# Two-layer conditioned transformer trunk with token mixers and gated feed-forward blocks

A Trainium2 kernel in Tile, and a series of changes to it. Each change is traced through the code, then its result is given.

The kernel runs two layers over 512 tokens of width 1024, each a token mixer followed by a gated feed-forward block, with shifts, scales and gates computed from the condition `c`. Most weights arrive by DMA in `raw` and `ada` tiles, and most matmul operands are split into F32R high and low parts so that three matmuls stand for one float32 product. `ffn` builds the gated activations, partly by a seven-product block scheme, and then sums 22 row blocks of `w2` into eight open PSUM banks while a side generator accumulates later condition vectors. Most working tiles share the 52-slot tag `s` of `heap`, and all PSUM banks share the 8-slot tag `b` of `pp`. The scheduler adds the semaphores, while `manual_schedule` keeps the PE in code order throughout, and ACT, DVE and Pool as well in the main part of `ffn`.

## The inputs

The reference program's inputs, by name, type and shape:

~~~text
x: float32 [1, 512, 1024]
c: float32 [1, 1024]
positions: int32 [1, 512]
ada_w: float32 [2, 1024, 6144]
ada_b: float32 [2, 6144]
mix_norm: float32 [2, 1024]
ffn_norm: float32 [2, 1024]
ffn_w1: float32 [2, 1024, 5632]
ffn_w2: float32 [2, 2816, 1024]
ab_w_in: float32 [1, 1024, 3672]
gla_gate_up: float32 [1, 16, 256]
gla_gate_b: float32 [1, 256]
gla_out_norm: float32 [1, 128]
dsa_q_norm: float32 [1, 128]
dsa_k_norm: float32 [1, 128]
ab_w_out: float32 [1, 1024, 1024]
cd_w_in: float32 [1, 1024, 2048]
pool_w: float32 [1, 4, 128, 128]
pool_scale: float32 [1, 512]
sb_q_norm: float32 [1, 128]
sb_k_norm: float32 [1, 128]
cd_w_out: float32 [1, 1024, 1024]
~~~

## The kernel

This version passes the check below. Parts that the changes do not touch are left out, as marked.

~~~python
import math
import numpy as np
import concourse.bass as bass
import concourse.tile as tile
from concourse import mybir
from concourse._compat import with_exitstack
F32 = mybir.dt.float32
F32R = mybir.dt.float32r
BF16 = mybir.dt.bfloat16
I32 = mybir.dt.int32
AF = mybir.ActivationFunctionType
ALU = mybir.AluOpType
PSUM = bass.MemoryType.PSUM
P = 128
T = 512
D = 1024
KD = D // P
NTB = T // P
FF = 2816
NF = FF // P
EPS = 1e-6
NEG = -1e30
FLOOR = -3e38
TAKEN = -3.3e38
TAKEN_TH = -3.2e38
HEAP = 52
EXPLN = "natural_log_exp_and_others"
KC = {}
def _consts():
    parts = []
    def add(name, a):
        a = np.broadcast_to(np.asarray(a, np.float32), (P, np.asarray(a).shape[-1]))
        KC[name] = (sum(q.shape[1] for q in parts), a.shape[1])
        parts.append(a)
# ... lines 35 to 53 left out
_KC = _consts()
_KA = ("ident", "ones", "addmask", "topmask", "gmask", "strict", "tri")
@with_exitstack
def trunk(ctx, tc, x, c, positions, ada_w, ada_b, ffn_w1, ffn_w2, ab_w_in, gla_gate_up,
# ... lines 58 to 60 left out
    V = nc.vector
    G = nc.gpsimd
    mm = nc.tensor.matmul
    const = ctx.enter_context(tc.tile_pool(name="const", bufs=1))
    rawp = ctx.enter_context(tc.tile_pool(name="rawp", bufs=2))
    adap = ctx.enter_context(tc.tile_pool(name="adap", bufs=2))
    wp = ctx.enter_context(tc.tile_pool(name="wp", bufs=4))
    hp = ctx.enter_context(tc.tile_pool(name="hp", bufs=4))
    gatep = ctx.enter_context(tc.tile_pool(name="gatep", bufs=1))
    heap = ctx.enter_context(tc.tile_pool(name="heap", bufs=HEAP))
    tiny = ctx.enter_context(tc.tile_pool(name="tiny", bufs=8))
    pp = ctx.enter_context(tc.tile_pool(name="pp", bufs=8, space=PSUM))
    ET = mybir.EngineType
    MANUAL = {ET.PE, ET.Activation, ET.DVE, ET.Pool}
    ctx.enter_context(tc.manual_schedule(engines={ET.PE}))
    uid = [0]
    def nm(s):
        uid[0] += 1
        return f"{s}_{uid[0]}"
    def slot(dt=F32, w=512, name="s"):
        return heap.tile([P, w], dt, tag="s", name=nm(name))
    def bank(name="b"):
        return pp.tile([P, 512], F32, tag="b", name=nm(name))
    def small(w=1, name="t"):
        return tiny.tile([P, w], F32, tag=f"t{w}", name=nm(name))
    def ada_tile():
        return adap.tile([P, 1024], F32, tag="ada", name=nm("ada"))
    def raw_tile():
        return rawp.tile([P, 2048], F32, tag="raw", name=nm("raw"))
    def whl(w=1024):
        return (wp.tile([P, w], F32R, tag="whi", name=nm("whi")),
                wp.tile([P, w], F32R, tag="wlo", name=nm("wlo")))
    lo_eng = [nc.vector]
    def split(hi, lo, src):
        act(hi, src, AF.Copy)
        lo_eng[0].tensor_tensor(lo, src, hi, op=ALU.subtract)
    def mm3(ps, ah, al, bh, bl, first, last):
        mm(ps, ah, bh, start=first, stop=False)
        mm(ps, ah, bl, start=False, stop=False)
        mm(ps, al, bh, start=False, stop=last)
    def mm3_late(ps, ops):
        n = len(ops)
        for i, (ah, al, bh, bl, w_is_a) in enumerate(ops):
            mm(ps, ah, bh, start=i == 0, stop=False)
            mm(ps, *((ah, bl) if w_is_a else (al, bh)), start=False, stop=False)
        for i, (ah, al, bh, bl, w_is_a) in enumerate(ops):
            mm(ps, *((al, bh) if w_is_a else (ah, bl)), start=False, stop=i == n - 1)
    cond = const.tile([P, 8], F32, name="cond")
    craw = const.tile([P, 8], F32, name="craw")
    nc.scalar.dma_start(craw, c[0].rearrange("(p j) -> p j", j=8))
    cond2 = const.tile([P, 16], F32, name="cond2")
    kt = const.tile([P, kc.shape[1]], F32, name="kt")
    K0 = 2 * P + 66
    nc.scalar.dma_start(kt[:, 0:K0], kc[:, 0:K0])
    prmT = const.tile([P, P + 9], F32, name="prmT")
    nc.scalar.dma_start(prmT, prm)
    prm2T = prmT[:, P:P + 9]
    def K(name):
        o, w = KC[name]
        return kt[:, o:o + w]
    ident = K("ident")
    ones = K("ones")
    idle = const.tile([P, 512], BF16, name="idle")
    G.memset(idle, 0.0)
    nhalf = const.tile([P, 8], F32, name="nhalf")
    G.memset(nhalf, -0.5)
    act(cond, craw, AF.Silu)
    condz = const.tile([P, 8, 32], F32, name="condz")
    G.memset(condz, 0.0)
    V.tensor_copy(condz[:, :, 0:1], cond.unsqueeze(2))
    craw2 = const.tile([P, 16], F32, name="craw2")
    for r in (0, 64):
        nc.gpsimd.dma_start(craw2[r:r + 64], c[0].rearrange("(p j) -> p j", j=16))
    act(cond2, craw2, AF.Silu)
    xh = [[None, None] for _ in range(NTB)]
    def load_x(eng):
        for tb in range(NTB):
            for n in range(2):
                xh[tb][n] = slot(name="x")
                eng.dma_start(xh[tb][n], x[0, tb * P:(tb + 1) * P, n * 512:(n + 1) * 512])
    posi = const.tile([P, NTB], I32, name="posi")
    posr = slot(I32, name="posr")
    gup = const.tile([P, 256], F32, name="gup")
# ... lines 144 to 146 left out
    adaT = const.tile([P, 2, 48], F32, name="adaT")
    amul = const.tile([P, 2, 2, 8], F32, name="amul")
    C1, C2, C3 = 6.25, 17.0 / 512.0, -1.7817820414e-5
    MAGIC = 12582912.0
    LIM = 3.1415925
# ... lines 152 to 154 left out
        V.tensor_scalar(k, ang, 1.0 / (2 * math.pi), MAGIC, ALU.mult, ALU.add)
        yield
        V.tensor_scalar(k, k, -MAGIC, None, ALU.add)
        yield
        for cc in (C1, C2, C3):
            V.scalar_tensor_tensor(ang, k, -cc, ang, ALU.mult, ALU.add)
            yield
        V.tensor_scalar(ang, ang, LIM, -LIM, ALU.min, ALU.max)
        act(sin_out, ang, AF.Sin)
        act(k, ang, AF.Abs)
        act(cos_out, k, AF.Sin, bias=K("halfpi"), scale=-1.0)
        yield
    def ada_mm(ps, rows, j0, j1):
        for j in range(j0, j1):
            g = j % 4
            mm(ps[32 * g:32 * g + 32, :], condz[:, j, :], rows[j], start=j < 4, stop=j >= 4)
    def ada_strip(l, s, acc2, lag):
        src = ada_w[l].rearrange("(p j) n -> p j n", j=8)
        for n in range(2):
            acc = slot(name="acc")
            for q in range(2):
                c0 = s * D + n * 512 + q * 256
                rows = []
                for h in range(2):
                    rt = ada_tile().rearrange("p (j n) -> p j n", j=4)
                    tc.keep_in_program_order(nc.sync.dma_start(rt, src[:, 4 * h:4 * h + 4, c0:c0 + 256]))
                    rows += [rt[:, j] for j in range(4)]
                for _ in range(lag):
                    yield
                ps = bank("ad")
                ada_mm(ps[:, 0:256], rows, 0, 8)
                act(acc[:, q * 256:(q + 1) * 256], ps[:, 0:256], AF.Copy)
            acc2.append(acc)
    def ada_cols(l, s, acc2):
        ps = bank("ac")
        for k in range(8):
            mm(ps[:, k:k + 1], acc2[k // 4][:, (k % 4) * P:(k % 4 + 1) * P], ones[:, 0:1],
               start=True, stop=True)
        V.tensor_tensor(adaT[:, l, s * 8:s * 8 + 8], ps[:, 0:8],
                        prmT[:, l * 48 + s * 8:l * 48 + s * 8 + 8], op=ALU.add)
    def ada_amul(l, which):
        V.scalar_tensor_tensor(amul[:, l, which, :], adaT[:, l, 8 + 24 * which:16 + 24 * which], 1.0,
                               prmT[:, 96 + 16 * which + l * 8:104 + 16 * which + l * 8],
                               ALU.add, ALU.mult)
    def ada_acc(dst, rt, col, first):
        r3 = rt.rearrange("p (j n) -> p j n", j=2)
        for j in range(2):
            if first and j == 0:
                V.tensor_scalar(dst, r3[:, j], col(j), None, ALU.mult)
            else:
                V.scalar_tensor_tensor(dst, r3[:, j], col(j), dst, ALU.mult, ALU.add)
    def ada_vec(l, s, acc2):
        src = ada_w[l].rearrange("(p j) n -> p j n", j=8)
        for n in range(2):
            c0 = s * D + n * 512
            acc = slot(name="acc")
            b = slot(w=512, name="abrow")
            nc.scalar.dma_start(b[0:1], ada_b[l:l + 1, c0:c0 + 512])
            for q in range(4):
                rt = ada_tile()
                tc.keep_in_program_order(nc.sync.dma_start(
                    rt.rearrange("p (j n) -> p j n", j=2), src[:, 2 * q:2 * q + 2, c0:c0 + 512]))
                yield
                ada_acc(acc, rt, lambda j: cond[:, 2 * q + j:2 * q + j + 1], q == 0)
            V.tensor_tensor(acc[0:1], acc[0:1], b[0:1], op=ALU.add)
            hi, lo = slot(F32R, name="acchi"), slot(F32R, name="acclo")
            V.tensor_copy(hi, acc)
            V.tensor_tensor(lo, acc, hi, op=ALU.subtract)
            acc2.append((hi, lo))
    def ada_pair(l, s0, acc2):
        src = ada_w[l].rearrange("(p j) n -> p j n", j=16)
        for n in range(2):
            dst = slot(name="acc")
            acc2.append(dst)
            for q in range(8):
                rt = ada_tile()
                r3 = rt.rearrange("p (j n) -> p j n", j=2)
                for v in range(2):
                    c0 = (s0 + v) * D + n * 512
                    tc.keep_in_program_order(nc.sync.dma_start(
                        r3[64 * v:64 * v + 64], src[:, 2 * q:2 * q + 2, c0:c0 + 512]))
                yield
                ada_acc(dst, rt, lambda j: cond2[:, 2 * q + j:2 * q + j + 1], q == 0)
    def pair_fin(l, s0, acc2):
        ps = bank("ac")
        for k in range(8):
            mm(ps[:, 2 * k:2 * k + 2], acc2[k // 4][:, (k % 4) * P:(k % 4 + 1) * P], K("sel"),
               start=True, stop=True)
        at = slice(s0 * 8, s0 * 8 + 16)
        V.tensor_tensor(adaT[:, l, at].rearrange("p (v k) -> p k v", v=2),
                        ps[:, 0:16].rearrange("p (k v) -> p k v", v=2),
                        prmT[:, l * 48 + s0 * 8:l * 48 + s0 * 8 + 16].rearrange("p (v k) -> p k v", v=2),
                        op=ALU.add)
        ada_amul(l, s0 // 3)
    def ada_fin(l, s, acc2):
        ada_cols(l, s, acc2)
        if s in (1, 4):
            ada_amul(l, s // 3)
    def gate_bcast(acc2):
        g = gatep.tile([P, D], F32, tag="g", name=nm("gate"))
        for n in range(2):
            ps = bank("gb")
            for i in range(2):
                mm(ps, onesr, acc2[n][i], start=i == 0, stop=i == 1)
            act(g[:, n * 512:(n + 1) * 512], ps, AF.Copy)
        return g
    def rstd(dst, src, n, inv):
        G.tensor_scalar(dst, src, inv, EPS, ALU.mult, ALU.add)
        G.tensor_tensor(dst, dst, nhalf[:, 0:n], op=ALU.pow)
    def norm_tb(tb):
        ss = small(2, "ss")
        for n in range(2):
            junk = slot(BF16, name="junk")
            act(junk, xh[tb][n], AF.Square, accum_out=ss[:, n:n + 1])
        r = small(1, "r")
        G.tensor_tensor(r, ss[:, 0:1], ss[:, 1:2], op=ALU.add)
        rstd(r, r, 1, 1.0 / D)
        xn = [slot(name="xn"), slot(name="xn")]
        for n in range(2):
            V.tensor_scalar(xn[n], xh[tb][n], r, None, ALU.mult)
        return xn
    class H:
        pass
    def new_h():
        h = H()
        h.hi = [hp.tile([P, 2, T], F32R, tag="hhi", name=nm("hhi")) for _ in range(4)]
        h.lo = [hp.tile([P, 2, T], F32R, tag="hlo", name=nm("hlo")) for _ in range(4)]
        h.f = {}
        return h
    def h_k(h, l, which, xns, k, t0, hi_act):
        w = P * len(xns)
        tp = bank("tp")
        for i, xn in enumerate(xns):
            nc.tensor.transpose(tp[:, i * P:(i + 1) * P], xn[k // 4][:, (k % 4) * P:(k % 4 + 1) * P], ident)
        if which:
            if k % 2 == 0:
                h.f[k // 2, t0 // 256] = slot(name="hf").rearrange("p (k t) -> p k t", k=2)
            h32 = h.f[k // 2, t0 // 256][:, k % 2]
        else:
            h32 = slot(w=w, name="h32")
        act(h32, tp[:, 0:w], AF.Identity, scale=amul[:, l, which, k:k + 1],
            bias=adaT[:, l, which * 24 + k:which * 24 + k + 1])
        hi = h.hi[k // 2][:, k % 2, t0:t0 + w]
        lo = h.lo[k // 2][:, k % 2, t0:t0 + w]
        if hi_act:
            act(hi, h32, AF.Copy)
        else:
            V.tensor_copy(hi, h32)
        V.tensor_tensor(lo, h32, hi, op=ALU.subtract)
    def hT(h, k, a, b):
        return h.hi[k // 2][:, k % 2, a:b], h.lo[k // 2][:, k % 2, a:b]
    def load_cols(w, c0, n):
        rt = raw_tile()
        r3 = rt[:, 0:8 * n].rearrange("p (k n) -> p k n", k=8)
        nc.sync.dma_start(r3, w.rearrange("(k p) n -> p k n", p=P)[:, :, c0:c0 + n])
        return r3
    def cols_tile(r3, j):
        hi, lo = whl()
        h3 = hi.rearrange("p (k n) -> p k n", k=8)
        l3 = lo.rearrange("p (k n) -> p k n", k=8)
        split(h3, l3, r3[:, :, j * P:(j + 1) * P])
        return h3, l3
    def load_rows(w, k0, nk, c0, n):
        rt = raw_tile()
        r3 = rt[:, 0:nk * n].rearrange("p (k n) -> p k n", k=nk)
        nc.sync.dma_start(r3, w[k0 * P:(k0 + nk) * P, c0:c0 + n].rearrange("(k p) n -> p k n", p=P))
        return r3
    def f1(ps, w3, h, a, b, M=P, late=False):
        if late:
            mm3_late(ps, [(w3[0][:, k, 0:M], w3[1][:, k, 0:M]) + hT(h, k, a, b) + (True,) for k in range(KD)])
            return
        for k in range(KD):
            hh, hl = hT(h, k, a, b)
            mm3(ps, w3[0][:, k, 0:M], w3[1][:, k, 0:M], hh, hl, k == 0, k == KD - 1)
    def f1_pair(w, c0, h):
        r3 = load_cols(w, c0, 256)
        res = []
        for j in range(2):
# ... lines 333 to 336 left out
            yield ps
    def f2_weights(w, c0):
        ws = []
        for q in range(2):
            r3 = load_rows(w, 4 * q, 4, c0, 512)
            for j in range(2):
                hi, lo = whl()
                split(hi.rearrange("p (k n) -> p k n", k=2), lo.rearrange("p (k n) -> p k n", k=2),
                      r3[:, 2 * j:2 * j + 2, :])
                ws.append((hi, lo))
        return ws
    def f2_mm(ps, ws, h, tb, k0, k1):
        for k in range(k0, k1):
            hh, hl = hT(h, k, tb * P, (tb + 1) * P)
            hi, lo = ws[k // 2]
            s = slice((k % 2) * 512, (k % 2 + 1) * 512)
            mm3(ps, hh, hl, hi[:, s], lo[:, s], k == 0, k == KD - 1)
    def f2(w, c0, h, done):
        ws = f2_weights(w, c0)
        for half in range(2):
# ... lines 357 to 365 left out
    class Pend:
        def __init__(self, lag):
            self.q, self.n, self.lag = [], 0, lag
        def add(self, fn):
            self.q.append((self.n + self.lag, fn))
        def step(self):
            self.n += 1
            while self.q and self.q[0][0] <= self.n:
                self.q.pop(0)[1]()
        def over(self, g):
            for _ in g:
                self.step()
                yield
    def residual(tb, n, ps, g):
        tmp = slot(name="res")
        V.tensor_tensor(tmp, ps, g[:, n * 512:(n + 1) * 512], op=ALU.mult)
        V.tensor_tensor(xh[tb][n], xh[tb][n], tmp, op=ALU.add)
    def out_weights(w, half):
        ws = []
        for q in range(2):
            r3 = load_rows(w, 4 * half + 2 * q, 2, 0, D)
            for j in range(2):
                hi, lo = whl()
                split(hi, lo, r3[:, j, :])
                ws.append((hi, lo))
        return ws
    def out_mm(ws, mix, tb, n):
        ps = bank("op")
        for k in range(4):
            s = slice(n * 512, (n + 1) * 512)
            mh, ml = mix.at(k, tb)
            mm3(ps, mh, ml, ws[k][0][:, s], ws[k][1][:, s], k == 0, k == 3)
        return ps
    class Mix:
        def __init__(self, by_tb):
            self.by_tb = by_tb
            self.t = [None] * 4
        def put(self, i):
            if self.t[i] is None:
                self.t[i] = (slot(F32R, name="mixhi"), slot(F32R, name="mixlo"))
            return self.t[i]
        def at(self, k, tb):
            i, j = (tb, k) if self.by_tb else (k, tb)
            return tuple(q[:, j * P:(j + 1) * P] for q in self.t[i])
    def run(main, *sides, keep=()):
        live = [iter(g) for g in sides]
        for _ in main:
            live = [g for g in live if next(g, "end") != "end"]
            for g in keep:
                next(g, None)
        while live:
            live = [g for g in live if next(g, "end") != "end"]
    def delay(g, n):
        for _ in range(n):
            yield
        yield from g
    def times(g, n):
        g = iter(g)
        while True:
            for _ in range(n):
                if next(g, "end") == "end":
                    return
            yield
    def chain(*gens):
        for g in gens:
            yield from g
# ... lines 432 to 453 left out
    def st_w(k):
        wt = slot(name="w0a"), slot(w=112, name="w0b")
        nc.sync.dma_start(wt[0], w0[k * P:(k + 1) * P, 0:512])
        nc.sync.dma_start(wt[1], w0[k * P:(k + 1) * P, 512:624])
        ws0[k] = wt
# ... lines 459 to 469 left out
    def warm(n):
        for _ in range(n):
            mm(wbank, idle[:, 0:P], idle, start=True, stop=True)
    def st_row(s_, n):
        ps = bank("ad")
        ada_mm(ps, rows[s_, n], 0, 8)
        acc = slot(name="acc")
        act(acc, ps, AF.Copy)
        return acc
# ... lines 479 to 490 left out
    def st_tp1(tp, k, tb):
        nc.tensor.transpose(tp[:, tb * P:(tb + 1) * P], xn0[tb][k // 4][:, (k % 4) * P:(k % 4 + 1) * P], ident)
    def st_tp(k):
        tp = bank("tp")
        for tb in range(NTB):
            st_tp1(tp, k, tb)
        return tp
    def st_h(k, tp):
        h32 = slot(name="h32")
        act(h32, tp, AF.Identity, scale=amul[:, 0, 0, k:k + 1], bias=adaT[:, 0, k:k + 1])
        hh, hl = hT(h0, k, 0, T)
        V.tensor_copy(hh, h32)
        V.tensor_tensor(hl, h32, hh, op=ALU.subtract)
    def st_w_split(k):
        wa, wb = ws0[k]
        whi, wlo = whl()
        act(whi[:, 0:512], wa, AF.Copy)
        act(whi[:, 512:624], wb, AF.Copy)
        V.tensor_tensor(wlo[:, 0:512], wa, whi[:, 0:512], op=ALU.subtract)
        V.tensor_tensor(wlo[:, 512:624], wb, whi[:, 512:624], op=ALU.subtract)
        return whi, wlo
# ... lines 512 to 527 left out
    posf = const.tile([P, NTB], F32, name="posf")
# ... lines 529 to 579 left out
    onesr = const.tile([P, P], F32R, name="onesr")
# ... lines 581 to 585 left out
    iw = const.tile([P, NTB, 8], F32, name="iw")
# ... lines 587 to 600 left out
    def iq_split(i):
        t = iqr[i]
        for e in range(2):
            a, b = slice(64 * e, 64 * e + 64), slice(64 - 64 * e, 128 - 64 * e)
            s2 = slot(F32R, name="iqs")
            act(s2[a], t[a], AF.Copy)
            V.tensor_tensor(s2[b], t[a], s2[a], op=ALU.subtract)
            iqs.append(s2)
    def small_stuff():
# ... lines 610 to 661 left out
        for p in range(2):
            e2 = slot(name="ge2")
            dec = const.tile([P, 8], F32, name=nm("gdec"))
# ... lines 665 to 734 left out
    def rot_tables(norm):
# ... lines 736 to 750 left out
        return Cx, Sx
    def head_rstd(raw, dst):
        ss = small(4, "hss")
        for hh in range(4):
            junk = slot(BF16, w=P, name="junk")
            act(junk, raw[:, hh * P:(hh + 1) * P], AF.Square, accum_out=ss[:, hh:hh + 1])
        rstd(dst, ss, 4, 1.0 / P)
    def qk_rope(tabs, is_q, outs, pend):
        Cx, Sx = tabs
        def done(tb, ps):
# ... lines 761 to 776 left out
            if is_q:
                ns = const.tile([P, 8], F32, name=nm("qsc"))
# ... lines 779 to 796 left out
    def in_dsa():
        dq["q"] = [slot(name="dqT") for _ in range(4)]
        dq["k"] = [slot(name="dkT") for _ in range(4)]
        dq["v"] = [slot(name="dv") for _ in range(NTB)]
        pend = Pend(3)
        yield from f2(w_ab, 2064, h0, qk_rope(rot_tables(dsa_k_norm), False, ("head", dq["k"]), pend))
        yield from pend.over(f2(w_ab, 1552, h0, qk_rope(rot_tables(dsa_q_norm), True, ("tb", dq["q"]), pend)))
        yield from pend.over(f2(w_ab, 2576, h0, lambda tb, ps: act(dq["v"][tb], ps, AF.Copy)))
# ... lines 805 to 854 left out
        def sA(tb):
            ab = [bank("at"), bank("at")]
            for p in range(2):
                for e in range(2):
                    mm(ab[e][:, p * P:(p + 1) * P], gq[("kp", p)][64 * e:64 * e + 64, tb * P:(tb + 1) * P],
                       gq[("qp", p)][64 * e:64 * e + 64, tb * P:(tb + 1) * P], start=True, stop=True)
            for e in range(2):
                V.copy_predicated(att[tb % 2][:, e * 256:(e + 1) * 256], K("gmask").bitcast(I32), ab[e][:, 0:256])
# ... lines 863 to 912 left out
    def dsa():
# ... lines 914 to 928 left out
        def s1b(u):
            t, sm_, rs = stt[u]
            V.reciprocal(rs, sm_)
            V.tensor_scalar(t, t, rs, None, ALU.mult)
            stt[u] = t
# ... lines 934 to 953 left out
        LA, LB = 3, 5
# ... lines 955 to 971 left out
    def late_x():
        load_x(nc.sync)
        for n in range(2):
            gb0.append(slot(name="gb0"))
            nc.sync.dma_start(gb0[n], ada_b[0, 2 * D + n * 512:2 * D + (n + 1) * 512].partition_broadcast(P))
        yield
# ... lines 978 to 981 left out
    g = gatep.tile([P, D], F32, tag="g", name=nm("gate"))
# ... lines 983 to 986 left out
    def outproj_first(w, half, mix, g):
        ws = out_weights(w, half)
        for tb in range(NTB):
            for n in range(2):
                ps = out_mm(ws, mix, tb, n)
                residual(tb, n, ps, g)
                yield
# ... lines 994 to 1003 left out
    for _ in op:
        pass
    def boundary(ws, mix, g, l, which, nxt):
        h = new_h()
        xa = []
        for tb in range(3):
            for n in range(2):
                residual(tb, n, out_mm(ws, mix, tb, n), g)
            if tb < 2:
                xa.append(norm_tb(tb))
        for n in range(2):
            for k in range(4 * n, 4 * n + 4):
                h_k(h, l, which, xa, k, 0, False)
            residual(3, n, out_mm(ws, mix, 3, n), g)
        return tail(h, l, which, nxt)
    def tail(h, l, which, nxt):
        xb = [norm_tb(2), norm_tb(3)]
        it = nxt(h)
        next(it)
        next(it)
        next(it)
        for k in range(8):
            h_k(h, l, which, xb, k, 256, False)
        for _ in it:
            pass
        return h
    def ffn_first(l):
        w1 = ffn_w1[l]
        def nxt(h):
            rg = load_cols(w1, 0, 256)
            ru = load_cols(w1, FF, 256)
            pss = []
            for i in range(2):
                for r3 in (rg, ru):
                    w3 = cols_tile(r3, i)
                    ps = bank("f1")
                    f1(ps[:, 0:256], w3, h, 0, 256, late=True)
                    pss.append((ps, w3))
                    yield
            for ps, w3 in pss:
                f1(ps[:, 256:512], w3, h, 256, 512)
            h.first = [p_ for p_, _ in pss]
            yield
        return nxt
    NP = 4
    NQ = (NF - NP) // 2
    def ffn(l, h, g, side2=(), last=False, nxt=None):
        w1, w2 = ffn_w1[l], ffn_w2[l]
        gt = {}
        def glu(i, pg, pu):
            s = slot(name="silu")
            act(s, pg, AF.Silu)
            gt[i] = slot(name="g")
            V.tensor_tensor(gt[i], s, pu, op=ALU.mult)
        for i in range(2):
            glu(i, h.first[2 * i], h.first[2 * i + 1])
        acc = [[None, None] for _ in range(NTB)]
        gs = [None] * NF
        def gsplit(src):
            ghi, glo = slot(F32R, name="ghi"), slot(F32R, name="glo")
            split(ghi, glo, src)
            return ghi, glo
        def kt_load(i):
            kt.r3 = load_rows(w2, i, 2, 0, D)
        def kt(i):
            if i % 2 == 0 and i:
                kt_load(i)
            hi, lo = whl()
            split(hi, lo, kt.r3[:, i % 2, :])
            if i < NP:
                t = gsplit(gt[i])
                gs[i] = [t + (0,), t + (256,)]
            elif i % 2 == 0:
                t = [gsplit(gt[i, n]) for n in range(2)]
                for p in range(2):
                    gs[i + p] = [t[n] + (256 * p,) for n in range(2)]
            return hi, lo
        def mmk(i, q, tb, n):
            if acc[tb][n] is None:
                acc[tb][n] = bank("w2")
            ghi, glo, o = gs[i][tb // 2]
            hi, lo = q
            t = slice(o + (tb % 2) * P, o + (tb % 2 + 1) * P)
            s = slice(n * 512, (n + 1) * 512)
            mm3(acc[tb][n], ghi[:, t], glo[:, t], hi[:, s], lo[:, s], i == 0, i == NF - 1)
        def w1_tile(i):
            if i % 2 == 0:
                w1_tile.r = [load_cols(w1, i * P, 256), load_cols(w1, FF + i * P, 256)]
            return [cols_tile(r3, i % 2) for r3 in w1_tile.r]
        ht = {}
        f = h.f
        def t_split(name, src, j, dst=None):
            hi, lo = dst or (slot(F32R, name="thi"), slot(F32R, name="tlo"))
            h3, l3 = (q if dst else q.rearrange("p (k t) -> p k t", k=2) for q in (hi, lo))
            split(h3, l3, src)
            ht[name, j] = h3, l3
        def t_sums():
            for j in range(2):
                V.tensor_tensor(f[j, 0], f[j, 1], f[j, 0], op=ALU.subtract)
                V.tensor_tensor(f[j, 1], f[j + 2, 1], f[j, 1], op=ALU.subtract)
                V.tensor_tensor(f[j + 2, 1], f[j + 2, 1], f[j, 0], op=ALU.subtract)
                V.tensor_tensor(f[j + 2, 0], f[j + 2, 0], f[j + 2, 1], op=ALU.subtract)
                t_split("T2", f[j + 2, 1], j)
                yield
            for name, (r, c_) in (("T3", (0, 1)), ("T1", (0, 0))):
                for j in range(2):
                    t_split(name, f[j + r, c_], j)
                yield
        def t4_split():
            for j in range(2):
                t_split("T4", f[j + 2, 0], j, (h.hi[j][:, :, 256:512], h.lo[j][:, :, 256:512]))
        def moving(name, k):
            if name == "B11":
                return hT(h, k, 0, 256)
            if name == "B21":
                return hT(h, k + 4, 0, 256)
            if name == "B22":
                return hT(h, k + 4, 256, 512)
            return tuple(q[:, k % 2] for q in ht[name, k // 2])
# ... lines 1123 to 1134 left out
        NS = 7 * NQ
        def prep(s):
# ... lines 1137 to 1140 left out
            if s >= NS:
                return
            q, st = divmod(s, 7)
            (a11, a12), (a21, a22) = raw[2 * q], raw[2 * q + 1]
            if st == 0:
                prep.x = gatep.tile([P, D], F32, tag="g", name=nm("s1")).rearrange("p (k n) -> p k n", k=4)
                V.tensor_tensor(prep.x, a21, a22, op=ALU.add)
            if st == 1:
                prep.y = [slot(name="s2").rearrange("p (k n) -> p k n", k=4) for _ in range(2)]
                for p in range(2):
                    c_ = slice(p * P, (p + 1) * P)
                    V.tensor_tensor(prep.y[p], prep.x[:, :, c_], a11[:, :, c_], op=ALU.subtract)
            if st == 2:
                V.tensor_tensor(a21, a11, a21, op=ALU.subtract)
            if st == 3:
                for p in range(2):
                    V.tensor_tensor(prep.y[p], a12[:, :, p * P:(p + 1) * P], prep.y[p], op=ALU.subtract)
            hi, lo = (t.rearrange("p (k n) -> p k n", k=4) for t in whl())
            if st in (2, 6):
                for p in range(2):
                    c_ = slice(p * P, (p + 1) * P)
                    split(hi[:, :, c_], lo[:, :, c_], prep.y[p])
            else:
                split(hi, lo, {0: a11, 1: a12, 3: a21, 4: prep.x, 5: a22}[st])
            wq[s] = hi, lo
            if st == 3 and 2 * q + 3 < 2 * NQ:
                q_load(2 * q + 3)
            if st == 5 and 2 * q + 4 < 2 * NQ:
                q_load(2 * q + 4)
            if s == NS - 7:
                kt_load(0)
        STEPS = (("a", True, "B11"), ("b", True, "B21"), ("a", False, "T2"), ("c", True, "T3"),
                 ("a", False, "T1"), ("c", False, "T4"), ("a", False, "B22"))
        cur = {}
        ends = {}
        def step_mm(s):
            bk, start, mv = STEPS[s % 7]
            if start:
                cur[bk] = bank("f1")
            hi, lo = wq.pop(s)
            for p in range(2):
                ps = cur[bk][:, p * 256:(p + 1) * 256]
                c_ = slice(p * P, (p + 1) * P)
                for k in range(4):
                    bh, bl = moving(mv, k)
                    mm(ps, hi[:, k, c_], bh, start=start and k == 0 and p == 0, stop=False,
                       skip_group_check=not start or p == 1)
                    mm(ps, hi[:, k, c_], bl, start=False, stop=False, skip_group_check=not start or p == 1)
                    mm(ps, lo[:, k, c_], bh, start=False, stop=k == 3, skip_group_check=not start or p == 1)
        def keep(name, src, fn=AF.Copy):
            ends[name] = slot(name="e")
            act(ends[name], src, fn)
        def fin_t2(i):
            V.tensor_tensor(ends["s"], ends["s"], ends["f"], op=ALU.mult)
            gt[i, 1] = ends["s"]
        def post(s):
            q, st = divmod(s, 7)
            i = NP + 2 * q
            a, b, c_ = cur["a"], cur.get("b"), cur.get("c")
            if st == 0:
                keep("p1", a)
                if q:
                    fin_t2(i - 2)
            elif st == 1:
                V.tensor_tensor(ends["p1"], b, ends["p1"], op=ALU.add)
            elif st == 2:
                keep("u2", a)
                act(ends["p1"], ends["p1"], AF.Silu)
            elif st == 3:
                keep("p7", c_)
            elif st == 4:
                keep("u4", a)
            elif st == 5:
                V.tensor_tensor(ends["u2"], c_, ends["u2"], op=ALU.add)
                V.tensor_tensor(ends["p7"], ends["u4"], ends["p7"], op=ALU.add)
                ends["f"] = ends["p7"]
            else:
                V.tensor_tensor(ends["p1"], ends["p1"], ends["u2"], op=ALU.mult)
                gt[i, 0] = ends["p1"]
# ... lines 1220 to 1223 left out
        with tc.manual_schedule(engines=MANUAL):
            nxt_t = w1_tile(2)
            sums = t_sums()
            for i in range(2, NP):
                cur_t = nxt_t
                if i + 1 < NP:
                    nxt_t = w1_tile(i + 1)
                    for n in range(3):
                        q_load(n)
                else:
                    prep(0)
                    prep(1)
                pss = []
                for n, w3 in enumerate(cur_t):
                    ps = bank("f1")
                    f1(ps, w3, h, 0, T)
                    pss.append(ps)
                    if i == NP - 1 and n == 0:
                        prep(2)
                    next(sums, None)
# ... lines 1244 to 1250 left out
            NT_ = 4
            side2 = iter(side2)
            for i in range(NF - NT_):
                if i + 2 < NF:
                    kts.append(kt(i + 2))
                for tb in range(NTB):
                    if tb % 2 == 0:
                        next(side2, None)
                    for n in range(2):
                        mmk(i, kts[i], tb, n)
            for _ in side2:
                pass
        for i in range(NF - NT_ + 2, NF):
            kts.append(kt(i))
        last4 = [(i, kts[i]) for i in range(NF - NT_, NF)]
        hn = None if last else new_h()
        xa = []
        for tb in range(NTB):
            for n in range(2):
                if tb == 3 and not last:
                    for k in range(4 * n, 4 * n + 4):
                        h_k(hn, l + 1, 0, xa, k, 0, False)
                for i, q in last4:
                    mmk(i, q, tb, n)
                if tb == 0:
                    y = slot(name="y")
                    act(y, acc[tb][n], AF.Copy)
                    acc[tb][n] = y
                    if n == 0:
                        continue
                    g = g()
                for m in range(2) if tb == 0 else (n,):
                    residual(tb, m, acc[tb][m], g)
                    if last:
                        nc.sync.dma_start(out[0, tb * P:(tb + 1) * P, m * 512:(m + 1) * 512], xh[tb][m])
            if tb < 2 and not last:
                xa.append(norm_tb(tb))
        if last:
            return None
        return tail(hn, l + 1, 0, nxt)
    h1 = boundary(out_weights(ab_w_out[0], 1), mixB, g, 0, 1, ffn_first(0))
    ada1 = {s_: [] for s_ in range(2, 6)}
    ada0[5], adap0 = [], []
    side0 = chain(ada_vec(0, 5, ada0[5]), ada_pair(1, 0, adap0), ada_vec(1, 2, ada1[2]))
    def cd_first(h):
        ws = f2_weights(cd_w_in[0], 512)
        pss = [bank("f2") for _ in range(NTB)]
        ops = [[hT(h, k, tb * P, (tb + 1) * P)
                + tuple(q[:, (k % 2) * 512:(k % 2 + 1) * 512] for q in ws[k // 2]) + (False,)
                for k in range(KD)] for tb in range(2)]
        for kk in range(4):
            for tb in range(2):
                for k in (2 * kk, 2 * kk + 1):
                    hh, hl, whi, wlo, _ = ops[tb][k]
                    mm(pss[tb], hh, whi, start=k == 0, stop=False)
                    mm(pss[tb], hl, whi, start=False, stop=False)
            if kk % 2:
                yield
        for kk in range(4):
            for tb in range(2):
                for k in (2 * kk, 2 * kk + 1):
                    hh, hl, whi, wlo, _ = ops[tb][k]
                    mm(pss[tb], hh, wlo, start=False, stop=k == KD - 1)
            if kk % 2:
                yield
        for tb in range(2, 4):
            f2_mm(pss[tb], ws, h, tb, 0, 8)
        h.first = pss
        yield
    def mid0():
        gate = gate_bcast(ada0[5])
        pair_fin(1, 0, adap0)
        return gate
    h2 = ffn(0, h1, mid0, side0, nxt=cd_first)
    w_cd = cd_w_in[0]
    sb = {}
    def transpose_split(a, outs, tb, sc):
        tp = bank("tp")
        for hh in range(4):
            nc.tensor.transpose(tp[:, hh * P:(hh + 1) * P], a[:, hh * P:(hh + 1) * P], ident)
        if outs[0] == "tb":
            dst = [(outs[1][tb][0], outs[1][tb][1], tp)]
        else:
            dst = [tuple(t[:, tb * P:(tb + 1) * P] for t in outs[1][hh]) + (tp[:, hh * P:(hh + 1) * P],)
                   for hh in range(4)]
        for hi, lo, src in dst:
            act(hi, src, AF.Copy, scale=sc)
        for hi, lo, src in dst:
            V.scalar_tensor_tensor(lo, src, sc, hi, ALU.mult, ALU.subtract)
    def sb_norm(outs, scale_col, extra, pend):
        sc = const.tile([P, 1], F32, name=nm("sbsc"))
        V.tensor_scalar(sc, prm2T[:, scale_col:scale_col + 1], extra, None, ALU.mult)
        def done(tb, ps):
# ... lines 1344 to 1348 left out
            V.tensor_tensor(rw3, rw3, r.unsqueeze(2).to_broadcast([P, 4, P]), op=ALU.mult)
            pend.add(lambda: transpose_split(rw, outs, tb, sc))
        return done
    def in_cd():
# ... lines 1353 to 1356 left out
        for tb in range(NTB):
            qd(tb, h2.first[tb])
        yield from pend.over(f2(w_cd, 1024, h2, sb_norm(("tb", sb["k"]), 8, P ** -0.5, pend)))
        yield from pend.over(pool_mix(pend))
        sb["v"] = [slot(name="sv") for _ in range(NTB)]
        yield from pend.over(f2(w_cd, 1536, h2, lambda tb, ps: act(sb["v"][tb], ps, AF.Copy)))
    mixD = Mix(False)
    mixC = Mix(False)
    tri = const.tile([P, P], F32R, name="tri")
    tc.keep_in_program_order(V.tensor_copy(tri, K("tri")))
    UN = (((0, 0),), ((1, 0), (3, 384)), ((2, 0),))
    UW = (512, 512, 256)
    where = {0: (0, 0), 1: (1, 0), 3: (1, 384), 2: (2, 0)}
    def diag(ap, u):
        if u == 1:
            return ap.rearrange("p (a b) -> p a b", b=P)[:, 0::3, :]
        return ap[:, 0:P].unsqueeze(1)
    def SBSTEPS(A, B, C):
        return ((A, 0), (A, 1), (B, 0), (A, 2), (B, 1), (C, 0, A, 3), (), (B, 2), (C, 1), (), (B, 3), (C, 2), (),
                (C, 3))
# ... lines 1377 to 1449 left out
    def pool_mix(pend):
        pw = slot(name="pw")
        nc.scalar.dma_start(pw.rearrange("p (g d) -> p g d", g=4), pool_w[0].rearrange("g c d -> c g d"))
        gi = 0
        for c0 in (0, 256):
            for ps in f1_pair(w_cd, c0, h2):
                u = slot(name="pu")
                act(u, ps, AF.Copy)
# ... lines 1458 to 1466 left out
                po = slot(name="po")
                V.scalar_tensor_tensor(po, s, 1.0 / w, u, ALU.mult, ALU.subtract)
                t16 = small(16, "t16")
                V.tensor_tensor(t16, s[:, 0:16], K("icnt")[:, gi * 16:gi * 16 + 16], op=ALU.mult)
                V.tensor_tensor(po[:, 0:16], t16, u[:, 0:16], op=ALU.subtract)
                pend.add(lambda gi=gi, po=po: pool_out(gi, po, pw))
                gi += 1
                yield
    def pool_out(gi, po, pw):
        ps = bank("py")
        mm(ps, pw[:, gi * P:(gi + 1) * P], po, start=True, stop=True)
        sc = prm2T[:, 3 + gi:4 + gi]
        hi, lo = mixC.put(gi)
        act(hi, ps, AF.Copy, scale=sc)
        V.scalar_tensor_tensor(lo, ps, sc, hi, ALU.mult, ALU.subtract)
    tc.keep_in_program_order(nc.scalar.preload_act_table_set(EXPLN))
    gl = {}
    def fin1():
        gl["g1"] = gate_bcast(ada1[2])
        yield
    def l1_main():
        yield from in_cd()
        yield from outproj_first(cd_w_out[0], 0, mixC, gl["g1"])
    lo_eng[0] = nc.gpsimd
    ad = chain(*(ada_strip(1, s_, ada1[s_], 1) for s_ in (3, 4)))
    run(l1_main(), fin1(), delay(sbatt(), 6), keep=(ad,))
    for _ in ad:
        pass
    for s_ in (3, 4):
        ada_fin(1, s_, ada1[s_])
    lo_eng[0] = nc.vector
    h3 = boundary(out_weights(cd_w_out[0], 1), mixD, gl["g1"], 1, 1, ffn_first(1))
    ffn(1, h3, lambda: gate_bcast(ada1[5]), ada_vec(1, 5, ada1[5]), last=True)
_INS = ["x", "c", "positions", "ada_w", "ada_b", "ffn_w1", "ffn_w2", "ab_w_in", "gla_gate_up",
        "dsa_q_norm", "dsa_k_norm", "ab_w_out", "cd_w_in", "pool_w", "cd_w_out"]
_PRM = ["ada_b", "mix_norm", "ffn_norm", "gla_gate_b", "gla_out_norm", "pool_scale", "sb_q_norm", "sb_k_norm"]
def _arrays(inputs):
    a = {n: np.ascontiguousarray(inputs[n]) for n in _INS}
    a["prm"] = np.ascontiguousarray(np.concatenate([inputs[n].reshape(-1, P) for n in _PRM]).T)
    w = inputs["ab_w_in"][0]
    a["w0"] = np.ascontiguousarray(np.concatenate([w[:, 3088:3672], w[:, 1000:1040]], axis=1))
    a["kc"] = _KC
    return a
def kernel(**inputs):
    import concourse.bacc as _bacc
# ... lines 1512 to 1514 left out
    for name, a in _arrays(inputs).items():
        arrays[f"in_{name}_dram"] = a
        aps.append(nc.dram_tensor(f"in_{name}_dram", a.shape, mybir.dt.from_np(a.dtype),
                                  kind="ExternalInput").ap())
    out = nc.dram_tensor("out_0_dram", (1, T, D), F32, kind="ExternalOutput").ap()
# ... lines 1520 to 1524 left out
~~~

## The check

Each version is built for the chip and then run in the instruction-level simulator with its race detector on. The run must end, and the outputs must be finite and agree with the reference within bounds. A version can fail by a data race (a PSUM bank conflict among them), a semaphore race, a deadlock, NaN or inf, wrong values, a read of memory that it has not written, or a refusal by the build. The simulator fills memory that was never written with NaN and refuses most reads of bytes that still belong to an earlier tile. Tile gives a tile its slot at its first write; tiles of one tag take their slots in the order in which the code first writes them, while other ready work may be reordered; a deadlock over slots is found when the kernel is built.

## Change 1, to the kernel above

~~~diff
--- before.py
+++ after.py
@@ -1066,10 +1066,10 @@
         def kt_load(i):
             kt.r3 = load_rows(w2, i, 2, 0, D)
         def kt(i):
-            if i % 2 == 0 and i:
-                kt_load(i)
             hi, lo = whl()
             split(hi, lo, kt.r3[:, i % 2, :])
+            if i % 2 and i + 1 < NF:
+                kt_load(i + 1)
             if i < NP:
                 t = gsplit(gt[i])
                 gs[i] = [t + (0,), t + (256,)]
~~~

The change moves the load of the next pair of `w2` row blocks from the start of an even `kt` call to just after the split in the preceding odd call. Two things are to be checked: whether every `kt` call splits the rows of its own `i` from `kt.r3`, and whether each earlier load's claim on a `raw` slot can be met in the new program order.

`NF` is 22. `kt(0)` and `kt(1)` split halves 0 and 1 of the rows that `kt_load(0)` put in `kt.r3`. Index 0 fails `if i % 2 and i + 1 < NF:`, and index 1 calls `kt_load(2)` after its split is emitted. `kt(2)` then splits half 0 of load 2, and `kt(3)` splits half 1 and calls `kt_load(4)`. The last load is 20, in `kt(19)`; `kt(21)` meets 22 < 22 and loads nothing. Every call splits its own row block.

`rawp` has two slots. Load 0 is coded at s = `NS - 7` = 56, the first step of q = 8, and the bounds on `q_load` last hold at q = 7, so the `raw` loads after load 0 are 2, 4, ..., 20. From 4 on, load m is coded in `kt(m-1)` and takes the slot of load m-4, last read by the splits of `kt(m-3)`, two calls earlier.

Load 2 takes the slot of a tile loaded before load 0. That tile's readers need nothing from load 2, whose first reader is the split in `kt(2)`, inside the loop over `NF - NT_`, where no `prep` call stands. No wait closes on itself.

Verdict: it passes the check.

Result: the version passed the check.

## Change 2, to the kernel above

~~~diff
--- before.py
+++ after.py
@@ -1317,11 +1317,7 @@
             f2_mm(pss[tb], ws, h, tb, 0, 8)
         h.first = pss
         yield
-    def mid0():
-        gate = gate_bcast(ada0[5])
-        pair_fin(1, 0, adap0)
-        return gate
-    h2 = ffn(0, h1, mid0, side0, nxt=cd_first)
+    h2 = ffn(0, h1, lambda: gate_bcast(ada0[5]), side0, nxt=cd_first)
     w_cd = cd_w_in[0]
     sb = {}
     def transpose_split(a, outs, tb, sc):
~~~

The change removes `mid0` and passes the first `ffn` call a lambda that only calls `gate_bcast(ada0[5])`. Two things are to be checked: whether the gate is still built from a complete `ada0[5]` before `residual` reads it, and whether the layer 1 columns of `adaT` and `amul` that `h_k` reads for the next block are written beforehand.

`ada_vec(0, 5, ada0[5])` appends one `(hi, lo)` pair for each of n = 0 and 1. It is first in the chain and done by the ninth step of `side2`. The loop makes 36 steps and `for _ in side2:` drains the rest. `g = g()` runs later, at tb = 0, n = 1, after both `act(y, acc[tb][n], AF.Copy)` copies, which let two banks go. The gate is complete before `residual` reads it.

The layer 1 sums for the first shift and scale are the two tiles in `adap0`, finished by `ada_pair(1, 0, adap0)` inside the same loop. The removed `pair_fin(1, 0, adap0)` turned them into `adaT[:, 1, 0:16]` and, through `ada_amul(1, 0)`, into `amul[:, 1, 0]`. All code from that last sum to `h_k(hn, l + 1, 0, xa, k, 0, False)` is printed, and none of it writes these columns; `ada_fin(1, ...)` runs later and serves s = 3 and 4.

At tb = 3, k = 0, the `AF.Identity` activation takes its bias from `adaT[:, 1, 0:1]` and its scale from `amul[:, 1, 0, 0:1]`. Both are read without ever being written.

Verdict: it reads memory that it has not written, or goes out of bounds.

Result: the version read memory that it had not written, or went out of bounds.

~~~text
RuntimeError: Attempt to read data for sbuf tensor adaT_110 (id: 18) accessed memory that's uninitialized
~~~

## Change 3, to the kernel above

~~~diff
--- before.py
+++ after.py
@@ -221,8 +221,9 @@
             V.tensor_copy(hi, acc)
             V.tensor_tensor(lo, acc, hi, op=ALU.subtract)
             acc2.append((hi, lo))
-    def ada_pair(l, s0, acc2):
+    def ada_pair(l, s0):
         src = ada_w[l].rearrange("(p j) n -> p j n", j=16)
+        acc2 = []
         for n in range(2):
             dst = slot(name="acc")
             acc2.append(dst)
@@ -235,6 +236,8 @@
                         r3[64 * v:64 * v + 64], src[:, 2 * q:2 * q + 2, c0:c0 + 512]))
                 yield
                 ada_acc(dst, rt, lambda j: cond2[:, 2 * q + j:2 * q + j + 1], q == 0)
+        yield
+        pair_fin(l, s0, acc2)
     def pair_fin(l, s0, acc2):
         ps = bank("ac")
         for k in range(8):
@@ -1180,13 +1183,12 @@
             hi, lo = wq.pop(s)
             for p in range(2):
                 ps = cur[bk][:, p * 256:(p + 1) * 256]
-                c_ = slice(p * P, (p + 1) * P)
                 for k in range(4):
+                    c_ = slice(p * P, (p + 1) * P)
                     bh, bl = moving(mv, k)
-                    mm(ps, hi[:, k, c_], bh, start=start and k == 0 and p == 0, stop=False,
-                       skip_group_check=not start or p == 1)
-                    mm(ps, hi[:, k, c_], bl, start=False, stop=False, skip_group_check=not start or p == 1)
-                    mm(ps, lo[:, k, c_], bh, start=False, stop=k == 3, skip_group_check=not start or p == 1)
+                    mm(ps, hi[:, k, c_], bh, start=start and k == 0, stop=False)
+                    mm(ps, hi[:, k, c_], bl, start=False, stop=False)
+                    mm(ps, lo[:, k, c_], bh, start=False, stop=k == 3)
         def keep(name, src, fn=AF.Copy):
             ends[name] = slot(name="e")
             act(ends[name], src, fn)
@@ -1260,6 +1262,7 @@
                         mmk(i, kts[i], tb, n)
             for _ in side2:
                 pass
+        g = g()
         for i in range(NF - NT_ + 2, NF):
             kts.append(kt(i))
         last4 = [(i, kts[i]) for i in range(NF - NT_, NF)]
@@ -1272,17 +1275,9 @@
                         h_k(hn, l + 1, 0, xa, k, 0, False)
                 for i, q in last4:
                     mmk(i, q, tb, n)
-                if tb == 0:
-                    y = slot(name="y")
-                    act(y, acc[tb][n], AF.Copy)
-                    acc[tb][n] = y
-                    if n == 0:
-                        continue
-                    g = g()
-                for m in range(2) if tb == 0 else (n,):
-                    residual(tb, m, acc[tb][m], g)
-                    if last:
-                        nc.sync.dma_start(out[0, tb * P:(tb + 1) * P, m * 512:(m + 1) * 512], xh[tb][m])
+                residual(tb, n, acc[tb][n], g)
+                if last:
+                    nc.sync.dma_start(out[0, tb * P:(tb + 1) * P, n * 512:(n + 1) * 512], xh[tb][n])
             if tb < 2 and not last:
                 xa.append(norm_tb(tb))
         if last:
@@ -1290,8 +1285,8 @@
         return tail(hn, l + 1, 0, nxt)
     h1 = boundary(out_weights(ab_w_out[0], 1), mixB, g, 0, 1, ffn_first(0))
     ada1 = {s_: [] for s_ in range(2, 6)}
-    ada0[5], adap0 = [], []
-    side0 = chain(ada_vec(0, 5, ada0[5]), ada_pair(1, 0, adap0), ada_vec(1, 2, ada1[2]))
+    ada0[5] = []
+    side0 = chain(ada_vec(0, 5, ada0[5]), ada_pair(1, 0), ada_vec(1, 2, ada1[2]))
     def cd_first(h):
         ws = f2_weights(cd_w_in[0], 512)
         pss = [bank("f2") for _ in range(NTB)]
@@ -1317,11 +1312,7 @@
             f2_mm(pss[tb], ws, h, tb, 0, 8)
         h.first = pss
         yield
-    def mid0():
-        gate = gate_bcast(ada0[5])
-        pair_fin(1, 0, adap0)
-        return gate
-    h2 = ffn(0, h1, mid0, side0, nxt=cd_first)
+    h2 = ffn(0, h1, lambda: gate_bcast(ada0[5]), side0, nxt=cd_first)
     w_cd = cd_w_in[0]
     sb = {}
     def transpose_split(a, outs, tb, sc):
~~~

The change calls `pair_fin` inside `ada_pair`, calls `g()` before the last `kt` calls, drops the `y` copies, and gives each half in `step_mm` its own `start`. Two things are to be checked: whether `pp` has a bank for `pair_fin` and `gate_bcast` beside the open `acc` banks, and whether partial sums in both halves of a `cur` bank survive until later steps add to them.

All PSUM tiles share tag `b` of `pp`, eight slots. At i = 0 `mmk` opens the eight `acc` banks, and they take matmuls until i = 21. `side2` steps twice per i; after 8 yields of `ada_vec` and 17 of the new `ada_pair`, step 26, at i = 12 and tb = 2, runs `pair_fin`. Its `bank("ac")` is a ninth bank. The PE keeps code order under `manual_schedule`, so the remaining `mmk` matmuls stand behind the `ac` matmul. That matmul waits for an `acc` bank, which is released only by a `residual` after those matmuls. The circle is closed with 8 of 8 slots held. `g = g()` asks for a `gb` bank against the same eight, but later in code.

In `step_mm` a `cur` bank is 2 KiB, with both halves in it. The Trainium skill's page "PSUM — Partial Sum Buffer" says that a starting matmul clears the written bits of the whole bank on the 32-partition quadrants that it writes. The start for p = 1 in step 0 clears the bits of half 0, so on the chip step 2 would overwrite the `B11` product there. That is a fault of the run, while the slot circle stops the build.

Verdict: it deadlocks.

Result: the version deadlocked.

~~~text
DeadlockException: Deadlock detected!
Tile ac_1279_6517 (needed by I-6518, InstMatmult from kernel.py::244) is waiting for a slot of tag 'b' of pool 'pp' (bufs=8); all of that tag's slots are held by w2_1184_5972, w2_1185_5976, w2_1186_5980, w2_1187_5984, w2_1189_5992, w2_1190_5996, w2_1191_6000, w2_1192_6004.
Tile whi_1288_6583 (needed by I-6585, InstActivation from kernel.py::95) is waiting for a slot of tag 'whi' of pool 'wp' (bufs=4); all of that tag's slots are held by whi_1260_6405, whi_1268_6451, whi_1273_6491, whi_1283_6545.
Tile raw_1304_6671 (needed by I-6672, InstDMACopy from kernel.py::323) is waiting for a slot of tag 'raw' of pool 'rawp' (bufs=2); all of that tag's slots are held by raw_1272_6489, raw_1287_6581.
[cut]
~~~

## Change 4, to the kernel above

~~~diff
--- before.py
+++ after.py
@@ -221,8 +221,9 @@
             V.tensor_copy(hi, acc)
             V.tensor_tensor(lo, acc, hi, op=ALU.subtract)
             acc2.append((hi, lo))
-    def ada_pair(l, s0, acc2):
+    def ada_pair(l, s0):
         src = ada_w[l].rearrange("(p j) n -> p j n", j=16)
+        acc2 = []
         for n in range(2):
             dst = slot(name="acc")
             acc2.append(dst)
@@ -1180,13 +1181,12 @@
             hi, lo = wq.pop(s)
             for p in range(2):
                 ps = cur[bk][:, p * 256:(p + 1) * 256]
-                c_ = slice(p * P, (p + 1) * P)
                 for k in range(4):
+                    c_ = slice(p * P, (p + 1) * P)
                     bh, bl = moving(mv, k)
-                    mm(ps, hi[:, k, c_], bh, start=start and k == 0 and p == 0, stop=False,
-                       skip_group_check=not start or p == 1)
-                    mm(ps, hi[:, k, c_], bl, start=False, stop=False, skip_group_check=not start or p == 1)
-                    mm(ps, lo[:, k, c_], bh, start=False, stop=k == 3, skip_group_check=not start or p == 1)
+                    mm(ps, hi[:, k, c_], bh, start=start and k == 0, stop=False)
+                    mm(ps, hi[:, k, c_], bl, start=False, stop=False)
+                    mm(ps, lo[:, k, c_], bh, start=False, stop=k == 3)
         def keep(name, src, fn=AF.Copy):
             ends[name] = slot(name="e")
             act(ends[name], src, fn)
@@ -1260,6 +1260,7 @@
                         mmk(i, kts[i], tb, n)
             for _ in side2:
                 pass
+        g = g()
         for i in range(NF - NT_ + 2, NF):
             kts.append(kt(i))
         last4 = [(i, kts[i]) for i in range(NF - NT_, NF)]
@@ -1272,17 +1273,9 @@
                         h_k(hn, l + 1, 0, xa, k, 0, False)
                 for i, q in last4:
                     mmk(i, q, tb, n)
-                if tb == 0:
-                    y = slot(name="y")
-                    act(y, acc[tb][n], AF.Copy)
-                    acc[tb][n] = y
-                    if n == 0:
-                        continue
-                    g = g()
-                for m in range(2) if tb == 0 else (n,):
-                    residual(tb, m, acc[tb][m], g)
-                    if last:
-                        nc.sync.dma_start(out[0, tb * P:(tb + 1) * P, m * 512:(m + 1) * 512], xh[tb][m])
+                residual(tb, n, acc[tb][n], g)
+                if last:
+                    nc.sync.dma_start(out[0, tb * P:(tb + 1) * P, n * 512:(n + 1) * 512], xh[tb][n])
             if tb < 2 and not last:
                 xa.append(norm_tb(tb))
         if last:
@@ -1290,8 +1283,8 @@
         return tail(hn, l + 1, 0, nxt)
     h1 = boundary(out_weights(ab_w_out[0], 1), mixB, g, 0, 1, ffn_first(0))
     ada1 = {s_: [] for s_ in range(2, 6)}
-    ada0[5], adap0 = [], []
-    side0 = chain(ada_vec(0, 5, ada0[5]), ada_pair(1, 0, adap0), ada_vec(1, 2, ada1[2]))
+    ada0[5] = []
+    side0 = chain(ada_vec(0, 5, ada0[5]), ada_pair(1, 0), ada_vec(1, 2, ada1[2]))
     def cd_first(h):
         ws = f2_weights(cd_w_in[0], 512)
         pss = [bank("f2") for _ in range(NTB)]
@@ -1317,11 +1310,7 @@
             f2_mm(pss[tb], ws, h, tb, 0, 8)
         h.first = pss
         yield
-    def mid0():
-        gate = gate_bcast(ada0[5])
-        pair_fin(1, 0, adap0)
-        return gate
-    h2 = ffn(0, h1, mid0, side0, nxt=cd_first)
+    h2 = ffn(0, h1, lambda: gate_bcast(ada0[5]), side0, nxt=cd_first)
     w_cd = cd_w_in[0]
     sb = {}
     def transpose_split(a, outs, tb, sc):
~~~

The change gives `ada_pair` a local `acc2`, drops `mid0` with its `pair_fin` call, calls `g()` before the last `kt` calls, removes the `y` copies and sets `start` per half in `step_mm`. Two things are to be checked: whether `adaT` and `amul` for layer 1 are written before `h_k` reads them, and whether `gate_bcast` can get a `pp` bank beside the open `acc` banks.

`ada_pair` now appends its two sums to a local list that it neither returns nor passes on, and `pair_fin(1, 0, ...)` is called nowhere between those sums and `h_k`. So `adaT[:, 1, 0:16]` and `amul[:, 1, 0]` are unwritten when `h_k(hn, l + 1, 0, ...)` reads them at tb = 3. That is a fault of the run. `step_mm` holds another: the start for p = 1 clears the written bits of half 0 in the same bank, so on the chip a later step would overwrite its partial sum. Both come after the build, where slots are assigned.

`pp` has eight slots of tag `b`. The eight `acc` banks are open from i = 0, and after the loop they still lack the matmuls of `last4`, i = 18 to 21. `g = g()` now stands before those, and `gate_bcast` asks for `bank("gb")`, a ninth bank. An `acc` bank is released by `residual(tb, n, acc[tb][n], g)`. That reads `g`, which `act` fills from the `gb` bank, and it also follows `last4` matmuls queued on the in-order PE behind the `gb` matmul. The gate waits for a bank and every bank waits for the gate: a deadlock in the build.

Verdict: it deadlocks.

Result: the version deadlocked.

~~~text
DeadlockException: Deadlock detected!
Tile gb_1316_6739 (needed by I-6740, InstMatmult from kernel.py::259) is waiting for a slot of tag 'b' of pool 'pp' (bufs=8); all of that tag's slots are held by w2_1184_5972, w2_1185_5976, w2_1186_5980, w2_1187_5984, w2_1189_5992, w2_1190_5996, w2_1191_6000, w2_1192_6004.
Tile whi_1384_7003 (needed by I-7005, InstActivation from kernel.py::95) is waiting for a slot of tag 'whi' of pool 'wp' (bufs=4); all of that tag's slots are held by whi_1305_6666, whi_1313_6709, whi_1319_6749, whi_1325_6761.
Tile raw_1459_7260 (needed by I-7261, InstDMACopy from kernel.py::321) is waiting for a slot of tag 'raw' of pool 'rawp' (bufs=2); all of that tag's slots are held by raw_1383_7001, raw_1388_7011.
[cut]
~~~
